# A change to a kernel

A Trainium2 kernel in raw Bass. Each change is traced through the code before it is run; then its result is given, and at the end why.

## The inputs

From the reference program:

~~~python
D_MODEL = 1024
BATCH = 1
SEQ = 512
DEPTH = 1
DEC_BATCH = 8
DEC_SEQ = 8
PAST_LEN = 2048
PAGE_SIZE = 128
SSM_WIDTH = D_MODEL // 2
SSM_GROUP = 16
SSM_GROUPS = SSM_WIDTH // SSM_GROUP
SSM_STATE = 64
DT_MIN = 0.001
DT_MAX = 0.1
SWA_HEADS = 8
SWA_KV_HEADS = 2
SWA_REP = SWA_HEADS // SWA_KV_HEADS
SWA_HEAD_DIM = 64
SWA_WIDTH = SWA_HEADS * SWA_HEAD_DIM
SWA_KV_WIDTH = SWA_KV_HEADS * SWA_HEAD_DIM
WINDOW = 128
REL_BUCKETS = 32
REL_MAX_DIST = 128
MEM_TOKENS = 256
MEM_HEADS = 4
MEM_HEAD_DIM = 128
MEM_WIDTH = MEM_HEADS * MEM_HEAD_DIM
N_BRANCHES = 3
IN_SPLITS = (SSM_WIDTH, SWA_WIDTH, SWA_KV_WIDTH, SWA_KV_WIDTH, MEM_WIDTH)
IN_COLS = sum(IN_SPLITS) + N_BRANCHES * D_MODEL
N_EXPERT_GROUPS = 4
EXPERTS_PER_GROUP = 8
N_EXPERTS = N_EXPERT_GROUPS * EXPERTS_PER_GROUP
TOP_K_IN_GROUP = 2
D_EXPERT = D_MODEL // 4
EPS = 1e-6
NEG_INF = -1e30
kernel_name = 'hybrid_s5_swa_sink_memx_hmoe_step'
~~~

The reference program's inputs, by name, type and shape:

~~~text
x_prompt: float32 [1, 512, 1024]
x_sample: float32 [8, 8, 1024]
cache_swa_k: float32 [1, 8, 128, 2, 64]
cache_swa_v: float32 [1, 8, 128, 2, 64]
state_ssm_re: float32 [1, 8, 32, 64]
state_ssm_im: float32 [1, 8, 32, 64]
cache_mem_k: float32 [1, 8, 256, 4, 128]
cache_mem_v: float32 [1, 8, 256, 4, 128]
mem_prompt: float32 [1, 256, 1024]
norm1_g: float32 [1, 1024]
w_in: float32 [1, 1024, 4864]
lam_re: float32 [1, 32, 64]
lam_im: float32 [1, 32, 64]
log_dt: float32 [1, 32]
bm_re: float32 [1, 32, 64, 16]
bm_im: float32 [1, 32, 64, 16]
cm_re: float32 [1, 32, 16, 64]
cm_im: float32 [1, 32, 16, 64]
d_skip: float32 [1, 512]
w_glu: float32 [1, 512, 512]
b_glu: float32 [1, 512]
sinks: float32 [1, 8]
rel_table: float32 [32, 8]
mem_norm_g: float32 [1, 1024]
w_mem_kv: float32 [1, 1024, 1024]
w_br_ssm: float32 [1, 512, 1024]
w_br_swa: float32 [1, 512, 1024]
w_br_mem: float32 [1, 512, 1024]
w_out: float32 [1, 1024, 1024]
norm2_g: float32 [1, 1024]
w_rg: float32 [1, 1024, 4]
b_rg: float32 [1, 4]
w_rexp: float32 [1, 1024, 32]
b_rexp: float32 [1, 32]
w_e_gate: float32 [1, 32, 1024, 256]
w_e_up: float32 [1, 32, 1024, 256]
w_e_down: float32 [1, 32, 256, 1024]
final_norm_g: float32 [1024]
~~~

## The kernel

This version passes the check below. Parts that the changes do not touch are left out, as marked.

~~~python
from contextlib import ExitStack
# ... lines 2 to 7 stand in the diff
ACT = mybir.ActivationFunctionType
AX = mybir.AxisListType.X
P = 128
D = 1024
KT = D // P
NP_, NB, NQ = 512, 8, 8
T = NP_ + NB * NQ
TT = 5
ROWS = [128, 128, 128, 128, 64]
TH = T // 2
G, CH, ST = 32, 16, 64
L = 8
NC = T // L
PC = NP_ // L
MEM, MH = 256, 4
MEM_SCALE = float(128) ** -0.5
# ... lines 24 to 30 stand in the diff
NBLOCKS = 34
RING = 4
EPS = 1e-6
TWO_PI_A, TWO_PI_B, TWO_PI_C = 6.28125, 0.0019354820251464844, -1.7484555314695172e-07
MAGIC = 12582912.0
O_W = 0
O_X = 8192
O_TH = 12800
O_Z = 17408
O_O = 19712
# ... lines 41 to 45 left out
O_RS = 30784
O_ID = 31360
O_ONE = 31488
O_SM = 31616
# ... lines 50 to 55 stand in the diff
S_A8 = 640
S_SC = 768
S_ST = 896
A_VT, A_Y, A_UC, A_TAIL = O_A, O_A + 4096, O_A + 8704, O_A + 12800
# ... lines 60 to 65 left out
A_MK, A_MV = O_A, O_A + 2048
A_MKV, A_KMT, A_SB, A_SKT = O_A + 4096, O_A + 6144, O_A + 7168, O_A + 7440
A_SC, A_PT, A_BI, A_SV, A_SVN, A_QZ = O_A + 8528, O_A + 10576, O_A + 12624, O_A + 14672, O_A + 15696, O_A + 16720
A_THG = O_A + 8704
O_QZS = A_QZ
O_QM = O_O + 2304
A_WG = O_A
M_X2 = O_X
M_X2T = O_X + 2048
M_G2, M_GF, M_WR, M_BR = O_TH, O_TH + 1024, O_TH + 2048, O_TH + 2336
# ... lines 76 to 85 stand in the diff
    return _at[0] - n
# ... lines 87 to 93 stand in the diff
def plan_jobs():
    jobs = ["ssq"] + [f"u{t}" for t in range(TT)] + [f"kv{t}" for t in range(TT)] + ["kT"]
    jobs += [f"q{m}" for m in range(4)] + [f"K{i}" for i in range(8)]
    jobs += [f"VT{i}" for i in range(4)] + [f"U{i}" for i in range(4)] + [f"B{i}" for i in range(4)]
    jobs += [f"g0{d}" for d in range(8)] + [f"qm{m}" for m in range(4)] + [f"Y{i}" for i in range(4)]
    jobs += [f"g{j}" for j in range(EARLY)]
    jobs += [f"Z{i}" for i in range(4)] + ["ssqm"] + [f"mm{i}" for i in range(4)] + ["kmT"]
# ... lines 101 to 111 left out
    return {j: i for i, j in enumerate(jobs)}
# ... lines 113 to 117 left out
FILL = [2, 2, 1, 1, 1, 1, 2, 1, 1, 2, 2, 2, 2, 2, 2, 0]
def pieces_at(step):
    first = sum(FILL[:step])
    return PIECES[first:first + FILL[step]] if step < len(FILL) else PIECES[first:]
# ... lines 122 to 128 left out
def build(nc, small, ssm, h0, xT, x, memT, wstream, wexp, bias, sbias, skT, sv, mkT, mv, cache_k, cache_v,
          const, rows, wr, out_y, out_kvp, out_mem, out_sk, out_sv, out_ssm):
    u_d = nc.dram_tensor("u_rows", [T, 512], F32)
    k_d = nc.dram_tensor("k_pad", [G, CH, 240], F32)
# ... lines 133 to 146 stand in the diff
        ps_ready = sem("ps_ready")
        ps_free = [sem(f"ps_free{i}") for i in range(4)]
        vec_step, act_step, pool_step = sem("vec_step"), sem("act_step"), sem("pool_step")
        w_ready = [sem(f"w_ready{i}") for i in range(RING)]
        w_used = sem("w_used")
        ld = {n: sem("ld_" + n) for n in ("small", "ssm", "xT", "const", "h0", "memT", "bias", "samp", "svn", "uc", "T",
                                          "x", "rows", "wr", "tab", "tb")}
        x_sq, ones_set, xn_ready = sem("x_sq"), sem("ones_set"), sem("xn_ready")
        u_sb, kv_sb, kT_sb, q_sb = sem("u_sb"), sem("kv_sb"), sem("kT_sb"), sem("q_sb")
        u_out, kvs_out, kz_out = sem("u_out"), sem("kvs_out"), sem("kz_out")
        exp_ssm, trig, ang_ready, par_ready = sem("exp_ssm"), sem("trig"), sem("ang_ready"), sem("par_ready")
        zero_set, y_built, vt_built = sem("zero_set"), sem("y_built"), sem("vt_built")
        ks_sb, vt_sb, ug_sb, b_sb = sem("ks_sb"), sem("vt_sb"), sem("ug_sb"), sem("b_sb")
        scan, scanned = sem("scan"), sem("scanned")
        yc_sb, gelu_in, gelu_th, zc_ready, z_sb = sem("yc_sb"), sem("gelu_in"), sem("gelu_th"), sem("zc_ready"), sem("z_sb")
        qm_sb, memn, memsq, mkv_sb, kmT_sb, thg_sb, zz_ready = (sem(n) for n in (
            "qm_sb", "memn", "memsq", "mkv_sb", "kmT_sb", "thg_sb", "zz_ready"))
        qz_ready, qzs_ready = sem("qz_ready"), sem("qzs_ready")
        stat_ready, exp_ready, p_ready, pt_ready, o_sb = (sem(n) for n in (
            "stat_ready", "exp_ready", "p_ready", "pt_ready", "o_sb"))
        ldmk, ldmv = [sem("ldmk0"), sem("ldmk1")], [sem("ldmv0"), sem("ldmv1")]
        gate_sb, gate_used, h_ready = sem("gate_sb"), sem("gate_used"), sem("h_ready")
        ss2, x2_ready, x2T_sb, lg_sb, gate_d, gate_e, m_onehot, rk_sb, slot_ready, tab_set, idx_ready = (
            sem(n) for n in ("ss2", "x2_ready", "x2T_sb", "lg_sb", "gate_d", "gate_e", "m_onehot", "rk_sb",
                             "slot_ready", "tab_set", "idx_ready"))
        xg_clear = sem("xg_clear")
        scat = sem("scat")
        mk_used, mv_used, t_ready, svn_ready, up_sb, ms_ready, root_ready = sem("mk_used"), sem("mv_used"), sem("t_ready"), sem("svn_ready"), sem("up_sb"), sem("ms_ready"), sem("root_ready")
        k_out = [sem(f"k_out{i}") for i in range(4)]
# ... lines 176 to 186 stand in the diff
        def pair(job):
            return J[job] % 4
        def filled(eng, job):
            eng.wait_ge(ps_ready, J[job] + 1)
        def free_count(job):
            return J[job] // 4 + 1
# ... lines 193 to 198 stand in the diff
            eng.wait_ge(idx_ready, 1)
            return eng.value_load(at(M_IDX + 256 + OVER, (1, 1), pn=1).bitcast(I32), min_val=0, max_val=OVER)
        class Chain:
            def __init__(self, eng, step):
                self.eng, self.step, self.count, self.last = eng, step, {}, None
            def do(self, ins, to=None, value=None):
                to = self.step if to is None else to
                ins.then_inc(to, 1)
                self.count[id(to)] = self.count.get(id(to), 0) + 1
                self.last = (to, self.count[id(to)] if value is None else value)
            def free(self, ins, job):
                self.do(ins, ps_free[pair(job)], free_count(job))
            def settle(self):
                self.eng.wait_ge(*self.last)
        @block.sync
        def _(sp):
            for s in range(RING):
                sp.dma_start(at(O_W + s * WB, (1, WB)), wstream[s]).then_inc(w_ready[s], 16)
            with sp.Fori(1, NBLOCKS // RING) as r:
                for s in range(RING):
                    sp.wait_ge(w_used, r * RING + (s + 1 - RING))
                    sp.dma_start(at(O_W + s * WB, (1, WB)), wstream[r * RING + s]).then_inc(w_ready[s], 16)
# ... lines 221 to 252 stand in the diff
            def take(job):
                if J[job] >= 4:
                    pe.wait_ge(ps_free[pair(job)], J[job] // 4)
            def weights():
# ... lines 257 to 259 left out
                return O_W + (b % RING) * WB
# ... lines 261 to 265 left out
            def mm(*a, **kw):
                return signed(nc.tensor.matmul(*a, **kw))
            def turn_tile(*a):
                return signed(nc.tensor.transpose(*a))
            def columns(job, w, wstep, src, kts):
                take(job)
                p = pair(job)
                for half in range(2):
                    for kt in range(kts):
                        last = mm(pat(p, half * 512, (1, TH)), at(w + kt * wstep, (1, 128)),
                                  at(src + kt * T + half * TH, (1, TH)), start=(kt == 0), stop=(kt == kts - 1))
                return last
            def rows_of(job, off, w, wn, n, src, t, kts=KT, wstep=None, srcw=T):
                wstep = wn if wstep is None else wstep
                R = ROWS[t]
                for kt in range(kts):
                    last = mm(pat(pair(job), off, (1, n), pn=R), at(src + kt * srcw + t * 128, (1, R)),
                              at(w + kt * wstep, (1, n)), start=(kt == 0), stop=(kt == kts - 1))
# ... lines 284 to 312 left out
            for m in range(4):
                if m % 2 == 0:
                    w = weights()
                columns(f"q{m}", w + (m % 2) * 128, 256, O_X, KT).then_inc(ps_ready, 1)
# ... lines 317 to 350 left out
            for d in range(8):
                if d % 2 == 0:
                    w = weights()
                columns(f"g0{d}", w + (d % 2) * 128, 256, O_X, KT).then_inc(ps_ready, 1)
                if d % 2:
                    owed.append((w_used, 1))
            for m in range(4):
                if m % 2 == 0:
                    w = weights()
                columns(f"qm{m}", w + (m % 2) * 128, 256, O_X, KT).then_inc(ps_ready, 1)
# ... lines 361 to 364 left out
            for i in range(4):
                take(f"Y{i}")
                for n in range(8):
                    g = 8 * i + n
                    dst = pat(pair(f"Y{i}"), n * 128, (1, 128), pn=NC)
# ... lines 370 to 372 left out
            for j in range(EARLY):
                if j % 2 == 0:
                    w = weights()
                columns(f"g{j}", w + (j % 2) * 128, 256, O_X, KT).then_inc(ps_ready, 1)
# ... lines 377 to 468 left out
            def outputs(n):
# ... lines 470 to 485 left out
                elif kind == "ws":
                    pe.wait_ge(ld["svn"], 16)
                    pe.wait_ge(svn_ready, 16)
                    for kv in range(2):
                        for bb in range(NB):
                            dst = pat(p, kv * 256 + bb * 32, (1, 32), pn=64)
# ... lines 492 to 516 left out
            def piece(name):
# ... lines 518 to 521 left out
                if kind == "g":
                    half = "ab".index(name[-1])
# ... lines 524 to 527 left out
                else:
                    src = {"c": O_Z, "p": O_O + n // 8 * 2304}[kind]
# ... lines 530 to 538 left out
                done = 0
# ... lines 540 to 559 left out
            for b in range(4):
# ... lines 561 to 564 left out
                owed.append((w_used, 1))
            for t in range(TT):
# ... lines 567 to 569 left out
                for kt in range(KT):
                    last = turn_tile(pat(pair(f"x2T{t}"), kt * 128, (1, R)),
                                               at(M_X2 + (t % 2) * 1024 + kt * 128, (1, 128), pn=R),
# ... lines 573 to 578 left out
                for kt in range(KT):
                    last = mm(pat(pair(f"lg{t}"), 0, (1, 36), pn=R), at(M_X2T + (t % 2) * 1024 + kt * 128, (1, R)),
                              at(M_WR + kt * 36, (1, 36)), start=(kt == 0), stop=(kt == KT - 1))
# ... lines 582 to 585 left out
            for t in range(TT + 1):
                R = ROWS[t] if t < TT else 128
                srcs = list(range(t)) + ([t] if t < TT else [])
                for n, s in enumerate(srcs):
                    K = ROWS[s]
                    lhs = at(R_TRI, (1, R), pn=K) if s == t else at(O_ONE, (1, R), pn=K)
                    last = mm(pat(p, t * 32, (1, 32), pn=R), lhs, at(R_M + s * 32, (1, 32), pn=K),
                              start=(n == 0), stop=(n == len(srcs) - 1))
# ... lines 594 to 639 stand in the diff
                last_job = max(j for j in J.values() if j % 4 == i)
                pe.wait_ge(ps_free[i], last_job // 4 + 1)
            def blocks(r0, r1):
                turn_rows(r0, 0)
                for k in range(4):
                    body(r0, k, first=(k == 0))
                if r1 - r0 > 2:
                    with pe.Fori(r0 + 1, r1 - 1) as r:
                        for k in range(4):
                            body(r, k)
                for k in range(4):
                    body(r1 - 1, k, last=(k == 3))
                turn_hidden(r1 - 1, 3)
                down(r1 - 1, 3)
            blocks(0, NE // 4)
            with pe.If(overflow(pe) > 0):
                blocks(NE // 4, BLK // 4)
        @block.scalar
        def _(act):
            c = Chain(act, act_step)
            fn = nc.scalar.activation
            act.dma_start(at(O_X, (1, KT * T)), xT).then_inc(ld["xT"], 16)
            act.dma_start(at(O_SM, (1, N_SMALL)), small).then_inc(ld["small"], 16)
            act.dma_start(at(O_TH, (1, 2048)), ssm).then_inc(ld["ssm"], 16)
            act.dma_start(at(O_ID, (1, 128)), const[:, 0:128]).then_inc(ld["const"], 16)
            act.wait_ge(ld["small"], 16)
            fn(at(O_SM + S_T, (1, 32)), at(O_SM + S_LD, (1, 32)), ACT.Exp).then_inc(exp_ssm, 1)
            act.wait_ge(ld["xT"], 16)
            fn(at(A_Y, (1, KT * T)), at(O_X, (1, KT * T)), ACT.Square).then_inc(x_sq, 1)
            act.wait_ge(ang_ready, 1)
            fn(at(O_SM + S_T + 32, (1, 32)), at(O_SM + S_T + 64, (1, 32)), ACT.Exp).then_inc(exp_ssm, 1)
            fn(at(O_SM + S_T + 96, (1, 64)), at(O_SM + S_T + 160, (1, 64)), ACT.Sin).then_inc(trig, 1)
            roots = [0]
            def root(ap):
                roots[0] += 1
                act.wait_ge(ms_ready, roots[0])
                fn(ap, ap, ACT.Sqrt).then_inc(root_ready, 1)
# ... lines 677 to 710 left out
            for i in range(4):
# ... lines 712 to 714 left out
                fn(at(A_GL + (i % 2) * 1024, (1, 1024), pn=NC), at(A_GL + (i % 2) * 1024, (1, 1024), pn=NC), ACT.Tanh,
                   scale=0.7978845608028654).then_inc(gelu_th, 1)
# ... lines 717 to 732 left out
            fn(at(A_MV, (1, KT * MEM)), at(A_MK, (1, KT * MEM)), ACT.Square).then_inc(memsq, 1)
# ... lines 734 to 746 left out
            def exponentials(n):
# ... lines 748 to 752 left out
                if kind in ("w", "ws"):
# ... lines 754 to 757 left out
                    fn(at(stat(n, 4), (1, 4)), at(stat(n, 2), (1, 4)), ACT.Exp).then_inc(exp_ready, 1)
# ... lines 759 to 799 left out
            def gate_half(name):
                j, half = int(name[1:-1]), "ab".index(name[-1])
# ... lines 802 to 804 left out
                c.free(fn(at(gate_slot(j) + half * TH, (1, TH)), pat(pair(name), 0, (1, TH)), ACT.Tanh, scale=0.5), name)
                if half:
# ... lines 807 to 820 left out
            def copy_x2T(t):
# ... lines 822 to 824 left out
                copy_out(f"x2T{t}", at(M_X2T + (t % 2) * 1024, (128, KT), (1, R)),
                         pat(pair(f"x2T{t}"), 0, (128, KT), (1, R)), x2T_sb)
            for t in range(TT):
                R = ROWS[t]
                act.wait_ge(h_ready, 15 + t + 1)
                fn(at(M_JUNK, (1, D), pn=R), at(O_H + t * D, (1, D), pn=R), ACT.Square,
                   accum_out=at(R_SS + t, (1, 1), pn=R)).then_inc(ss2, 1)
                root(at(R_SS + t, (1, 1), pn=R))
                if t >= 1:
                    copy_x2T(t - 1)
            copy_x2T(TT - 1)
# ... lines 836 to 865 stand in the diff
            for t in range(TT):
                R = ROWS[t]
                act.wait_ge(y_done, 2 * t + 1)
                fn(at(M_JUNK, (1, D), pn=R), at(O_H + t * D, (1, D), pn=R), ACT.Square,
# ... lines 870 to 872 left out
        def _(dve):
            c = Chain(dve, vec_step)
            v = nc.vector
            def sm(k, n=32, p0=0, pn=P):
                return at(O_SM + S_T + 32 * k, (1, n), p0=p0, pn=pn)
            def op(ins, settle=True):
                c.do(ins)
                if settle:
                    c.settle()
# ... lines 882 to 895 left out
            op(v.tensor_scalar(sm(8), sm(7), 1.0 / 6.283185307179586, MAGIC, ALU.mult, ALU.add))
# ... lines 897 to 907 left out
            for kt in range(KT):
                ins = v.scalar_tensor_tensor(at(O_X + kt * T, (1, T)), at(O_X + kt * T, (1, T)),
# ... lines 910 to 916 left out
            pr, pi = O_PW, O_PW + 288
# ... lines 918 to 971 left out
            for hf in range(2):
                dims = ((144, 16), (CH, 9), (1, CH))
                g0 = 16 * hf
                dst = at(A_Y + g0 * 144, *dims)
# ... lines 976 to 979 left out
                ins = v.tensor_tensor(at(A_Y + g0 * 144, (1, 2304)), at(A_Y + g0 * 144, (1, 2304)), at(tmp, (1, 2304)), ALU.add)
# ... lines 981 to 985 left out
            for hf in range(2):
                dims = ((128, 16), (CH, L), (1, CH))
# ... lines 988 to 992 left out
                ins = v.tensor_tensor(at(O_O + g0 * 128, (1, 2048)), at(O_O + g0 * 128, (1, 2048)), at(tmp, (1, 2048)), ALU.add)
# ... lines 994 to 1047 left out
            def advance(src, dst, k):
                v.tensor_tensor(at(t1, (64, 2), (32, 2), (1, G)), at(O_SM + S_A8, (64, 2), (32, 2), (1, G)),
                                at(A_S + src, (0, 2), (CS, 2), (1, G)), ALU.mult).then_inc(scan, 1)
# ... lines 1051 to 1062 left out
            for n in range(NB):
                src, dst = (64 + n) * G, (73 + n) * G
# ... lines 1065 to 1092 left out
            for kt in range(KT):
                ins = v.scalar_tensor_tensor(at(A_MK + kt * MEM, (1, MEM)), at(A_MK + kt * MEM, (1, MEM)),
# ... lines 1095 to 1097 left out
            ins = v.scalar_tensor_tensor(at(O_Z, (1, 4 * T)), at(A_THG, (1, 4 * T)), 1.0, at(O_Z, (1, 4 * T)), ALU.add, ALU.mult)
# ... lines 1099 to 1102 left out
            def maxima(n):
# ... lines 1104 to 1108 left out
                if kind in ("w", "ws"):
# ... lines 1110 to 1117 left out
                    else:
# ... lines 1119 to 1121 left out
                        for kv in range(2):
                            ins = v.scalar_tensor_tensor(at(sc + kv * 512, (256, 2), (1, keys)),
# ... lines 1124 to 1218 left out
            for t in range(TT):
# ... lines 1220 to 1224 left out
                if t >= 2:
                    dve.wait_ge(x2_out[t % 2], 16 * (t // 2))
# ... lines 1227 to 1243 left out
            op(v.tensor_tensor(at(R_OG, (4, n5), (1, 4)), at(R_IOTA, (0, n5), (1, 4)), at(R_GX, (1, n5), (0, 4)), ALU.is_equal))
            op(v.tensor_tensor(at(R_TM, (32, n5), (8, 4), (1, 8)), at(R_LG + 4, (36, n5), (8, 4), (1, 8)),
                               at(R_OG, (4, n5), (1, 4), (0, 8)), ALU.mult))
            op(v.tensor_reduce(at(R_EP, (8, n5), (1, 8)), at(R_TM, (32, n5), (1, 8), (8, 4)), AX, ALU.add))
# ... lines 1248 to 1250 left out
            for t in range(n5):
                op(v.max_index(at(R_IX + 8 * t, (1, 8)).bitcast(U32), at(R_EM + 8 * t, (1, 8)), at(R_EP + 8 * t, (1, 8))), False)
            c.do(v.tensor_tensor(at(R_ED, (1, n5)), at(R_EM + 1, (8, n5)), at(R_EM, (8, n5)), ALU.subtract), gate_d)
            c.settle()
            op(v.tensor_copy(at(R_EK, (n5, 2), (1, n5)), at(R_IX, (1, 2), (8, n5)).bitcast(U32)))
            op(v.scalar_tensor_tensor(at(R_EK, (n5, 2), (1, n5)), at(R_GX, (0, 2), (1, n5)), 8.0, at(R_EK, (n5, 2), (1, n5)),
                                      ALU.mult, ALU.add))
            op(v.tensor_tensor(at(R_MK, (32, 2 * n5), (1, 32)), at(R_IOTA, (0, 2 * n5), (1, 32)),
                               at(R_EK, (1, 2 * n5), (0, 32)), ALU.is_equal))
            c.do(v.tensor_tensor(at(R_M, (1, 32 * n5)), at(R_MK, (1, 32 * n5)), at(R_MK + 32 * n5, (1, 32 * n5)), ALU.add), m_onehot)
            dve.wait_ge(gate_e, 2)
            op(v.tensor_reduce(at(R_W0, (1, n5)), at(R_GE, (4, n5), (1, 4)), AX, ALU.add), False)
# ... lines 1263 to 1268 left out
            for t in range(TT + 1):
                R = ROWS[t] if t < TT else 128
                ins = v.tensor_copy(at(R_RK + 32 * t, (1, 32), pn=R), pat(pair("rk"), 32 * t, (1, 32), pn=R))
                if t < TT:
                    c.do(ins)
                else:
# ... lines 1275 to 1283 stand in the diff
            op(v.tensor_reduce(at(R_RA, (1, 10)), at(R_TM, (32, 10), (1, 32)), AX, ALU.add))
# ... lines 1285 to 1349 stand in the diff
            def combine(t):
                R = ROWS[t]
                h = at(O_H + t * D, (1, D), pn=R)
                dve.wait_ge(y_ld[t], 32)
                op(v.scalar_tensor_tensor(h, at(A_WG + t * 2048, (1, D), pn=R), at(R_W0 + t, (1, 1), pn=R), h, ALU.mult, ALU.add))
                c.do(v.scalar_tensor_tensor(h, at(A_WG + t * 2048 + D, (1, D), pn=R), at(R_W1 + t, (1, 1), pn=R), h,
                                            ALU.mult, ALU.add), y_done)
            def finish(t):
                R = ROWS[t]
                h = at(O_H + t * D, (1, D), pn=R)
                ss = at(R_SS + 8 + t, (1, 1), pn=R)
                dve.wait_ge(ssf, t + 1)
                op(v.tensor_scalar(ss, ss, 1.0 / D, EPS, ALU.mult, ALU.add))
                inverse(ss)
                c.do(v.scalar_tensor_tensor(h, h, ss, at(M_GF, (1, D), pn=R), ALU.mult, ALU.mult), y_done)
# ... lines 1365 to 1368 left out
        def _(pool):
            stores = [0]
            def store(dst, src):
                pool.dma_start(dst, src).then_inc(out_st, 16)
# ... lines 1373 to 1399 left out
            pool.dma_start(at(A_MK, (1, KT * MEM)), memT).then_inc(ld["memT"], 16)
# ... lines 1401 to 1433 left out
            for t in range(TT):
                R = ROWS[t]
                filled(pool, ("c7", "c7", "p7", "p7", "p15")[t])
                pool.dma_start(at(O_H + t * D, (1, D), pn=R), x[t * 128:t * 128 + R, :]).then_inc(ld["x"], 16)
            pool.wait_ge(gate_used, 16)
            pool.dma_start(at(M_G2, (1, 2048)), bass.AP(rows.tensor, rows.offset, [[0, P], [1, 2048]])).then_inc(ld["rows"], 16)
            pool.dma_start(at(M_WR, (1, 324)), wr).then_inc(ld["wr"], 16)
# ... lines 1441 to 1452 stand in the diff
                pool.dma_start(x2_d[t * 128:t * 128 + R, :], at(M_X2 + (t % 2) * 1024, (1, D), pn=R)).then_inc(x2_out[t % 2], 16)
            pool.wait_ge(slot_ready, 1)
            pool.wait_ge(tab_set, 16)
            for k in range(2):
                for t in range(TT):
                    R = ROWS[t]
                    pool.indirect_dma_start(
# ... lines 1460 to 1484 stand in the diff
                gather(i0 // 4, 1)
# ... lines 1486 to 1491 stand in the diff
                for s in range(2):
                    pool.wait_ge(y_sent[s], 16 * (i1 // 2))
            blocks(0, NE)
            with pool.If(overflow(pool) > 0):
                blocks(NE, BLK)
            for t in range(TT):
                R = ROWS[t]
                for k in range(2):
                    pool.dma_start(at(A_WG + t * 2048 + k * D, (1, D), pn=R),
                                   y_d[k * T + t * 128:k * T + t * 128 + R, :]).then_inc(y_ld[t], 16)
            for t in range(TT):
                R = ROWS[t]
                pool.wait_ge(y_done, 2 * t + 2)
                store(out_y[t * 128:t * 128 + R, :], at(O_H + t * D, (1, D), pn=R))
            pool.wait_ge(out_st, 16 * stores[0])
def columns_block(w, cols):
    w = w[:, cols]
    return w.reshape(-1, P, w.shape[1]).transpose(1, 0, 2).reshape(P, -1)
def kernel(**inputs):
# ... lines 1511 to 1534 left out
    at = np.cumsum([0, 512, 512, 256, 512])
# ... lines 1536 to 1556 left out
    wexp = cat([gu, dn], axis=2)
# ... lines 1558 to 1598 left out
~~~

## The check

Each version is built for the chip and then run in the instruction-level simulator with its race detector on. The run must end, and the outputs must be finite and agree with the reference within bounds. A version can fail by a data race, a semaphore race, a deadlock, NaN or inf, wrong values, a read of memory that it has not written, or a refusal by the build. The simulator fills memory that was never written with NaN and refuses most reads of bytes that still belong to an earlier tile.

## Change 1, to the kernel above

~~~diff
--- before.py
+++ after.py
@@ -2,6 +2,7 @@
 import concourse.bass as bass
 from concourse import mybir
 F32 = mybir.dt.float32
+F32R = mybir.dt.float32r
 U32 = mybir.dt.uint32
 I32 = mybir.dt.int32
 ALU = mybir.AluOpType
@@ -24,7 +25,8 @@
 SWA_SCALE = 0.125
 NE, DE = 32, 256
 PAIRS = 2 * T
-OVER = 8
+RB = 64
+OVER = 20
 BLK = NE + OVER
 NOROW = 4096
 WB = 2048
@@ -50,6 +52,7 @@
 O_PW = 32640
 O_A = 34368
 WORDS = 53136
+REGIONS = [(0, O_TH), (O_TH, O_A), (O_A, WORDS)]
 S_LR, S_LI, S_LD, S_G1, S_GM, S_BG, S_DS, S_SK, S_SS = 0, 32, 64, 96, 104, 112, 116, 148, 156
 N_SMALL = 158
 S_T = 160
@@ -76,10 +79,15 @@
 M_R = O_TH + 2372
 M_XG, M_XGT = 22528, 24576
 M_THE, M_HID, M_HT, M_YO = 26624, 27136, 27648, 28160
+M_XGL = [M_G2, O_PW]
+M_HTL = 12288
+E_GU, E_GH, E_DL = O_A, O_A + 8192, O_A + 16384
+E_D, E_DH, E_GL = 0, 4096, 8192
+assert E_DL + 2048 <= WORDS and M_HTL + 512 <= O_TH
 M_IDX = 30208
 M_JUNK = O_PW
 A_GL = A_TAIL
-C_TRI, C_IOTA, C_PF, C_NOROW, N_CONST = 128, 256, 288, 298, 338
+C_TRI, C_IOTA, C_PF, C_NOROW, N_CONST = 128, 256, 288, 298, 298 + BLK
 _at = [M_R]
 def _take(n):
     _at[0] += n
@@ -87,7 +95,7 @@
 R_TRI, R_IOTA, R_PF, R_NOROW = _take(128), _take(32), _take(10), _take(BLK)
 R_LG, R_GP, R_GM, R_IX = _take(36 * TT), _take(8 * TT), _take(8 * TT), _take(8 * TT)
 R_GX, R_GE, R_OG, R_EP, R_EM, R_ED = _take(TT), _take(4 * TT), _take(4 * TT), _take(8 * TT), _take(8 * TT), _take(TT)
-R_EK, R_MK, R_M, R_TM, R_TM2 = _take(2 * TT), _take(64 * TT), _take(32 * TT), _take(64 * TT), _take(256)
+R_EK, R_MK, R_M, R_TM = _take(2 * TT), _take(64 * TT), _take(32 * TT), _take(32 * OVER)
 R_RK, R_NB, R_RA, R_OB, R_FL, R_OV = _take(192), _take(96), _take(10), _take(10), _take(10), _take(10)
 R_SL, R_PI, R_W0, R_W1, R_SS = _take(10), _take(10), _take(TT), _take(TT), _take(16)
 assert _at[0] <= O_Z
@@ -133,14 +141,30 @@
     kvs_d = nc.dram_tensor("kv_sample", [64, 256], F32)
     x2_d = nc.dram_tensor("xn2_rows", [T, D], F32)
     y_d = nc.dram_tensor("expert_rows", [PAIRS, D], F32)
-    tab_d = nc.dram_tensor("pair_table", [P * BLK, 1], U32)
+    tab_d = nc.dram_tensor("pair_table", [RB * BLK, 1], U32)
+    def regions(name, dtype):
+        tensors = []
+        with ExitStack() as stack:
+            for i, (start, end) in enumerate(REGIONS):
+                tensors.append(stack.enter_context(nc.sbuf_tensor(f"{name}{i}", [P, end - start], dtype)))
+        return tensors
+    sb, sr = regions("sb", F32), regions("sr", F32R)
     with ExitStack() as ctx:
         def sem(name):
             return ctx.enter_context(nc.semaphore(name))
-        sb = ctx.enter_context(nc.sbuf_tensor("sb", [P, WORDS], F32))
         ps = [ctx.enter_context(nc.psum_tensor(f"ps{i}", [P, 1024], F32)) for i in range(4)]
+        def view(tensors, off, dims, p0=0, pn=P):
+            i = next(i for i, (_, end) in enumerate(REGIONS) if off < end) if isinstance(off, int) else 2
+            start, end = REGIONS[i]
+            if isinstance(off, int):
+                assert off + sum(s * (n - 1) for s, n in dims if s > 0) < end
+            return bass.AP(tensors[i], (off - start) + p0 * (end - start), [[end - start, pn]] + [[s, n] for s, n in dims])
         def at(off, *dims, p0=0, pn=P):
-            return bass.AP(sb, p0 * WORDS + off, [[WORDS, pn]] + [[s, n] for s, n in dims])
+            return view(sb, off, dims, p0, pn)
+        def r32(off, n):
+            return view(sr, off, [(1, n)])
+        def r32t(off, n):
+            return view(sr, off, [(RB, n), (1, RB)])
         def pat(i, off, *dims, p0=0, pn=P):
             return bass.AP(ps[i], p0 * 1024 + off, [[1024, pn]] + [[s, n] for s, n in dims])
         ident = at(O_ID, (1, 128))
@@ -176,11 +200,13 @@
         x2_out = [sem(f"x2_out{i}") for i in range(2)]
         y_ld = [sem(f"y_ld{i}") for i in range(TT)]
         wg_ready = [sem(f"wg_ready{i}") for i in range(4)]
-        wd_ready = [sem(f"wd_ready{i}") for i in range(4)]
+        wd_ready = [sem(f"wd_ready{i}") for i in range(2)]
+        gu_hi, gu_lo, d_hi, d_lo = sem("gu_hi"), sem("gu_lo"), sem("d_hi"), sem("d_lo")
         xg_ready = [sem(f"xg_ready{i}") for i in range(2)]
         y_sent = [sem(f"y_sent{i}") for i in range(2)]
-        xt_ps, xgT_ready, gu_ps, th_ready, hid_ready, hT_ps, hT_ready, y_ps, y_copied = (
-            sem(n) for n in ("xt_ps", "xgT_ready", "gu_ps", "th_ready", "hid_ready", "hT_ps", "hT_ready", "y_ps", "y_copied"))
+        xt_ps, xT_hi, xT_lo, gu_ps, th_ready, hid_ready, hT_ps, hT_hi, hT_lo, y_ps, y_copied = (
+            sem(n) for n in ("xt_ps", "xT_hi", "xT_lo", "gu_ps", "th_ready", "hid_ready", "hT_ps", "hT_hi", "hT_lo",
+                             "y_ps", "y_copied"))
         ssf, y_done = sem("ssf"), sem("y_done")
         out_st = sem("out_st")
         block = ctx.enter_context(nc.Block())
@@ -193,6 +219,9 @@
         def wait_pos(eng, sem_, r, k, d):
             if not isinstance(r, int) or 4 * r + k + d > 0:
                 eng.wait_ge(sem_, r * 4 + (k + d))
+        def wait_half(eng, sem_, r, k, d):
+            if not isinstance(r, int) or 8 * r + 2 * k + d > 0:
+                eng.wait_ge(sem_, r * 8 + (2 * k + d))
         def gate_slot(j):
             return O_UG + j * T if j < EARLY else O_PW + (j % 3) * T
         def overflow(eng):
@@ -221,32 +250,35 @@
             for b in range(NBLOCKS // RING * RING, NBLOCKS):
                 sp.wait_ge(w_used, b + 1 - RING)
                 sp.dma_start(at(O_W + (b % RING) * WB, (1, WB)), wstream[b]).then_inc(w_ready[b % RING], 16)
-            def gate_up(e, s):
-                sp.dma_start(at(A_WG + s * 4096, (1, 4096)), wexp[e, :, 0:4096]).then_inc(wg_ready[s], 16)
-            def down(e, s):
-                sp.dma_start(at(O_W + s * WB, (1, WB)), wexp[e, :, 4096:6144]).then_inc(wd_ready[s], 16)
+            def gate_up(e, k, c):
+                sp.dma_start(at(E_GU + (k % 2) * 4096 + c * 2048, (1, 2048)), wexp[e, :, c * 2048:c * 2048 + 2048])\
+                    .then_inc(wg_ready[k % 2 * 2 + c], 16)
+            def down(e, k):
+                sp.dma_start(at(E_D + (k % 2) * 2048, (1, 2048)), wexp[e, :, 4096:6144]).then_inc(wd_ready[k % 2], 16)
+            def load(e, r, k):
+                for c in range(2):
+                    wait_half(sp, gu_lo, r, k, c - 3)
+                    gate_up(e, k, c)
+                wait_pos(sp, d_lo, r, k, -1)
+                down(e, k)
             filled(sp, f"O{len(UNITS) - 1}")
             sp.wait_ge(out_st, 16 * 7)
             sp.wait_ge(o_sb, len(UNITS))
-            for s in range(4):
-                gate_up(s, s)
+            for k in range(2):
+                gate_up(k, k, 0)
+                gate_up(k, k, 1)
             sp.wait_ge(w_used, NBLOCKS)
-            for s in range(4):
-                down(s, s)
+            for k in range(2):
+                down(k, k)
+            for k in range(2, 4):
+                load(k, 0, k)
             with sp.Fori(1, NE // 4) as r:
-                for s in range(4):
-                    sp.wait_ge(gu_ps, r * 4 + (s - 3))
-                    gate_up(r * 4 + s, s)
-                    sp.wait_ge(y_ps, r * 4 + (s - 3))
-                    down(r * 4 + s, s)
+                for k in range(4):
+                    load(r * 4 + k, r, k)
             with sp.If(overflow(sp) > 0):
                 for j in range(OVER):
                     e = sp.value_load(at(M_IDX + 256 + j, (1, 1), pn=1).bitcast(I32), min_val=0, max_val=NE - 1)
-                    i = NE + j
-                    sp.wait_ge(gu_ps, i - 3)
-                    gate_up(e, i % 4)
-                    sp.wait_ge(y_ps, i - 3)
-                    down(e, i % 4)
+                    load(e, (NE + j) // 4, (NE + j) % 4)
         @block.tensor
         def _(pe):
             blocks_taken = [0]
@@ -594,46 +626,51 @@
             last.then_inc(ps_ready, 1)
             def turn_rows(r, k):
                 pe.wait_ge(xg_ready[k % 2], 32 * r + 16 * (k // 2 + 1))
-                wait_pos(pe, xgT_ready, r, k, 0)
+                wait_pos(pe, xT_lo, r, k, 0)
                 for kt in range(KT):
-                    last = turn_tile(pat(0, kt * 128, (1, 128)), at(M_XG + (k % 2) * 1024 + kt * 128, (1, 128)),
-                                               ident)
+                    last = turn_tile(pat(0, kt * 128, (1, 128)), at(M_XG + (k % 2) * 1024 + kt * 128, (1, 128)), ident)
                 last.then_inc(xt_ps, 1)
-            def gate_up(r, k, kts):
-                if kts[0] == 0:
-                    pe.wait_ge(wg_ready[k], 16 * r + 16)
-                    wait_pos(pe, xgT_ready, r, k, 1)
+            def gate_up(r, k, low):
+                xh, xl, dst = M_XGT + (k % 2) * 1024, M_XGL[k % 2], pat(1, (k % 2) * 512, (1, 512), pn=RB)
+                if not low:
+                    wait_pos(pe, xT_lo, r, k, 1)
                     wait_pos(pe, hid_ready, r, k, -1)
-                for kt in kts:
-                    last = mm(pat(1, (k % 2) * 512, (1, 512)), at(M_XGT + (k % 2) * 1024 + kt * 128, (1, 128)),
-                              at(A_WG + k * 4096 + kt * 512, (1, 512)), start=(kt == 0), stop=(kt == KT - 1))
-                if kts[-1] == KT - 1:
+                for kt in range(KT):
+                    if kt % 4 == 0:
+                        wait_half(pe, gu_lo if low else gu_hi, r, k, 1 + kt // 4)
+                    for src, w in ((xh, E_GL),) if low else ((xh, E_GH + (k % 2) * 4096), (xl, E_GH + (k % 2) * 4096)):
+                        last = mm(dst, r32(src + kt * RB, RB), r32(w + kt * 512, 512),
+                                  start=(not low and kt == 0 and src == xh), stop=(low and kt == KT - 1))
+                if low:
                     last.then_inc(gu_ps, 1)
             def turn_hidden(r, k):
                 wait_pos(pe, hid_ready, r, k, 1)
-                wait_pos(pe, hT_ready, r, k, 0)
+                wait_pos(pe, hT_lo, r, k, 0)
                 for c in range(2):
-                    last = turn_tile(pat(2, c * 128, (1, 128)), at(M_HID + (k % 2) * 256 + c * 128, (1, 128)),
-                                               ident)
+                    last = turn_tile(pat(2, c * 128, (1, 128)), at(M_HID + (k % 2) * 256 + c * 128, (1, 128)), ident)
                 last.then_inc(hT_ps, 1)
             def down(r, k):
-                pe.wait_ge(wd_ready[k % 4], 16 * r + 16)
-                wait_pos(pe, hT_ready, r, k, 1)
+                wait_pos(pe, hT_lo, r, k, 1)
+                wait_pos(pe, d_hi, r, k, 1)
                 wait_pos(pe, y_copied, r, k, 0)
-                for half in range(2):
-                    for c in range(2):
-                        last = mm(pat(3, half * 512, (1, 512)), at(M_HT + (k % 2) * 256 + c * 128, (1, 128)),
-                                  at(O_W + (k % 4) * WB + c * 1024 + half * 512, (1, 512)), start=(c == 0), stop=(c == 1))
+                hh, hl, wh = M_HT + (k % 2) * 256, M_HTL + (k % 2) * 256, E_DH + (k % 2) * 2048
+                for n, (src, w) in enumerate(((hh, wh), (hl, wh), (hh, E_DL))):
+                    if n == 2:
+                        wait_pos(pe, d_lo, r, k, 1)
+                    for half in range(2):
+                        for c in range(2):
+                            last = mm(pat(3, half * 512, (1, 512), pn=RB), r32(src + c * RB, RB),
+                                      r32(w + c * 1024 + half * 512, 512), start=(n == 0 and c == 0), stop=(n == 2 and c == 1))
                 last.then_inc(y_ps, 1)
             def body(r, k, first=False, last=False):
                 pr, pk = (r, k - 1) if k else (r - 1, 3)
                 nr, nk = (r, k + 1) if k < 3 else (r + 1, 0)
-                gate_up(r, k, range(0, 4))
+                gate_up(r, k, False)
                 if not first:
                     turn_hidden(pr, pk)
                 if not last:
                     turn_rows(nr, nk)
-                gate_up(r, k, range(4, 8))
+                gate_up(r, k, True)
                 if not first:
                     down(pr, pk)
             for i in range(4):
@@ -836,30 +873,52 @@
             act.wait_ge(gate_d, 1)
             fn(at(R_GE, (1, 20)), at(R_GE, (1, 20)), ACT.Exp).then_inc(gate_e, 1)
             fn(at(R_ED, (1, 5)), at(R_ED, (1, 5)), ACT.Exp).then_inc(gate_e, 1)
+            def high_gate_up(r, k, h):
+                act.wait_ge(wg_ready[k % 2 * 2 + h], 32 * r + 16 * (k // 2 + 1))
+                wait_pos(act, gu_ps, r, k, -1)
+                o = (k % 2) * 4096 + h * 2048
+                fn(r32(E_GH + o, 2048), at(E_GU + o, (1, 2048)), ACT.Copy).then_inc(gu_hi, 1)
+            def high_down(r, k):
+                act.wait_ge(wd_ready[k % 2], 32 * r + 16 * (k // 2 + 1))
+                wait_pos(act, y_ps, r, k, -1)
+                fn(r32(E_DH + (k % 2) * 2048, 2048), at(E_D + (k % 2) * 2048, (1, 2048)), ACT.Copy).then_inc(d_hi, 1)
             def rows_turned(r, k):
                 wait_pos(act, xt_ps, r, k, 1)
                 wait_pos(act, gu_ps, r, k, -1)
-                fn(at(M_XGT + (k % 2) * 1024, (1, 1024)), pat(0, 0, (1, 1024)), ACT.Copy).then_inc(xgT_ready, 1)
+                fn(r32t(M_XGT + (k % 2) * 1024, KT), pat(0, 0, (128, KT), (1, RB)), ACT.Copy).then_inc(xT_hi, 1)
+            def hidden_turned(r, k):
+                wait_pos(act, hT_ps, r, k, 1)
+                wait_pos(act, y_ps, r, k, -1)
+                fn(r32t(M_HT + (k % 2) * 256, 2), pat(2, 0, (128, 2), (1, RB)), ACT.Copy).then_inc(hT_hi, 1)
             def gate(r, k):
                 wait_pos(act, gu_ps, r, k, 1)
                 wait_pos(act, hid_ready, r, k, -1)
-                fn(at(M_THE + (k % 2) * 256, (1, 256)), pat(1, (k % 2) * 512, (1, 256)), ACT.Tanh, scale=0.5)\
+                fn(at(M_THE + (k % 2) * 256, (1, 256), pn=RB), pat(1, (k % 2) * 512, (1, 256), pn=RB), ACT.Tanh, scale=0.5)\
                     .then_inc(th_ready, 1)
-            def body(r, k, last=False):
+            def body(r, k, first=False, last=False):
+                pr, pk = (r, k - 1) if k else (r - 1, 3)
                 nr, nk = (r, k + 1) if k < 3 else (r + 1, 0)
+                high_down(r, k)
+                if not first:
+                    hidden_turned(pr, pk)
                 if not last:
+                    high_gate_up(nr, nk, 0)
                     rows_turned(nr, nk)
+                    high_gate_up(nr, nk, 1)
                 gate(r, k)
             def blocks(r0, r1):
+                for h in range(2):
+                    high_gate_up(r0, 0, h)
                 rows_turned(r0, 0)
                 for k in range(4):
-                    body(r0, k)
+                    body(r0, k, first=(k == 0))
                 if r1 - r0 > 2:
                     with act.Fori(r0 + 1, r1 - 1) as r:
                         for k in range(4):
                             body(r, k)
                 for k in range(4):
                     body(r1 - 1, k, last=(k == 3))
+                hidden_turned(r1 - 1, 3)
             blocks(0, NE // 4)
             with act.If(overflow(act) > 0):
                 blocks(NE // 4, BLK // 4)
@@ -1275,9 +1334,12 @@
                     c.free(ins, "rk")
             op(v.memset(at(R_RK + 32 * 4, (1, 32), p0=64, pn=64), 0.0))
             cnt, nb, inc, ovo = R_RK + 160, R_NB, R_NB + 32, R_NB + 64
-            op(v.tensor_scalar(at(nb, (1, 32)), at(cnt, (1, 32)), 128.0, None, ALU.is_gt))
-            for th in (256.0, 384.0, 512.0):
-                op(v.scalar_tensor_tensor(at(nb, (1, 32)), at(cnt, (1, 32)), th, at(nb, (1, 32)), ALU.is_gt, ALU.add))
+            def whole(dst, src, n, less):
+                op(v.tensor_scalar(at(dst, (1, n)), at(src, (1, n)), 1.0 / RB, -(less + RB / 2 - 0.5) / RB, ALU.mult, ALU.add))
+                op(v.tensor_scalar(at(dst, (1, n)), at(dst, (1, n)), MAGIC, None, ALU.add))
+                op(v.tensor_scalar(at(dst, (1, n)), at(dst, (1, n)), MAGIC, None, ALU.subtract))
+            whole(nb, cnt, 32, 1)
+            op(v.tensor_scalar(at(nb, (1, 32)), at(nb, (1, 32)), 0.0, None, ALU.max))
             op(v.tensor_tensor_scan(at(inc, (1, 32)), at(O_ONE, (1, 32)), at(nb, (1, 32)), 0.0, ALU.mult, ALU.add))
             op(v.tensor_tensor(at(ovo, (1, 32)), at(inc, (1, 32)), at(nb, (1, 32)), ALU.subtract))
             op(v.tensor_tensor(at(R_TM, (160, 2), (1, 160)), at(R_MK, (160, 2), (1, 160)), at(R_RK, (0, 2), (1, 160)), ALU.mult))
@@ -1285,65 +1347,86 @@
             op(v.tensor_tensor(at(R_TM, (32, 10), (1, 32)), at(R_MK, (32, 10), (1, 32)), at(ovo, (0, 10), (1, 32)), ALU.mult))
             op(v.tensor_reduce(at(R_OB, (1, 10)), at(R_TM, (32, 10), (1, 32)), AX, ALU.add), False)
             ra, ob, fl, ov, ek = (at(o, (1, 10)) for o in (R_RA, R_OB, R_FL, R_OV, R_EK))
-            op(v.tensor_scalar(ov, ra, 128.0, None, ALU.is_ge))
-            op(v.tensor_copy(fl, ov))
-            for th in (256.0, 384.0, 512.0):
-                op(v.scalar_tensor_tensor(fl, ra, th, fl, ALU.is_ge, ALU.add))
+            whole(R_FL, R_RA, 10, 0)
+            op(v.tensor_scalar(ov, fl, 1.0, None, ALU.is_ge), False)
             op(v.tensor_tensor(ob, ob, fl, ALU.add))
             op(v.tensor_scalar(ob, ob, float(NE - 1), None, ALU.add))
             op(v.tensor_tensor(ob, ob, ek, ALU.subtract))
             op(v.tensor_tensor(ob, ob, ov, ALU.mult))
             op(v.tensor_tensor(ob, ob, ek, ALU.add))
-            op(v.scalar_tensor_tensor(ra, fl, -128.0, ra, ALU.mult, ALU.add))
+            op(v.scalar_tensor_tensor(ra, fl, -float(RB), ra, ALU.mult, ALU.add))
             op(v.scalar_tensor_tensor(ra, ra, float(BLK), ob, ALU.mult, ALU.add))
             op(v.tensor_copy(at(R_SL, (1, 10)).bitcast(U32), ra), False)
             c.do(v.tensor_copy(at(R_PI, (1, 10)).bitcast(U32), at(R_PF, (1, 10))), slot_ready)
-            op(v.tensor_tensor(at(R_TM, (32, 8), (1, 32)), at(ovo, (0, 8), (1, 32)), at(R_IOTA, (1, 8), (0, 32)), ALU.is_le), False)
-            op(v.tensor_tensor(at(R_TM2, (32, 8), (1, 32)), at(inc, (0, 8), (1, 32)), at(R_IOTA, (1, 8), (0, 32)), ALU.is_gt))
-            op(v.tensor_tensor(at(R_TM, (1, 256)), at(R_TM, (1, 256)), at(R_TM2, (1, 256)), ALU.mult))
-            op(v.tensor_tensor(at(R_TM, (32, 8), (1, 32)), at(R_TM, (32, 8), (1, 32)), at(R_IOTA, (0, 8), (1, 32)), ALU.mult))
-            op(v.tensor_reduce(at(R_TM2, (1, 8)), at(R_TM, (32, 8), (1, 32)), AX, ALU.add))
-            op(v.tensor_copy(at(M_IDX + 256, (1, OVER)).bitcast(I32), at(R_TM2, (1, OVER))), False)
+            op(v.tensor_tensor(at(R_TM, (32, OVER), (1, 32)), at(inc, (0, OVER), (1, 32)), at(R_IOTA, (1, OVER), (0, 32)), ALU.is_le))
+            op(v.tensor_reduce(at(R_TM, (1, OVER)), at(R_TM, (32, OVER), (1, 32)), AX, ALU.add))
+            op(v.tensor_scalar(at(R_TM, (1, OVER)), at(R_TM, (1, OVER)), float(NE - 1), None, ALU.min))
+            op(v.tensor_copy(at(M_IDX + 256, (1, OVER)).bitcast(I32), at(R_TM, (1, OVER))), False)
             c.do(v.tensor_copy(at(M_IDX + 256 + OVER, (1, 1)).bitcast(I32), at(inc + 31, (1, 1))), idx_ready)
             dve.wait_ge(ld["tb"], 16)
             tb, tf, tg = M_IDX, M_IDX + 64, M_IDX + 128
-            op(v.tensor_copy(at(tf, (1, BLK)), at(tb, (1, BLK)).bitcast(U32)))
-            op(v.tensor_scalar(at(tg, (1, BLK)), at(tf, (1, BLK)), float(T), -float(T), ALU.is_ge, ALU.mult))
-            op(v.tensor_tensor(at(tf, (1, BLK)), at(tf, (1, BLK)), at(tg, (1, BLK)), ALU.add))
-            c.do(v.tensor_copy(at(tg, (1, BLK)).bitcast(U32), at(tf, (1, BLK))), idx_ready)
+            def ids(o):
+                return at(o, (1, BLK), pn=RB)
+            op(v.tensor_copy(ids(tf), ids(tb).bitcast(U32)))
+            op(v.tensor_scalar(ids(tg), ids(tf), float(T), -float(T), ALU.is_ge, ALU.mult))
+            op(v.tensor_tensor(ids(tf), ids(tf), ids(tg), ALU.add))
+            c.do(v.tensor_copy(ids(tg).bitcast(U32), ids(tf)), idx_ready)
             def hidden(r, k):
                 wait_pos(dve, th_ready, r, k, 1)
-                g, u = pat(1, (k % 2) * 512, (1, 256)), pat(1, (k % 2) * 512 + 256, (1, 256))
-                th, hid = at(M_THE + (k % 2) * 256, (1, 256)), at(M_HID + (k % 2) * 256, (1, 256))
+                g, u = pat(1, (k % 2) * 512, (1, 256), pn=RB), pat(1, (k % 2) * 512 + 256, (1, 256), pn=RB)
+                th, hid = at(M_THE + (k % 2) * 256, (1, 256), pn=RB), at(M_HID + (k % 2) * 256, (1, 256), pn=RB)
                 v.scalar_tensor_tensor(th, th, 1.0, g, ALU.add, ALU.mult).then_inc(t_ready, 1)
                 wait_pos(dve, t_ready, r, k, 1)
                 wait_pos(dve, hT_ps, r, k, -1)
                 v.tensor_tensor(hid, th, u, ALU.mult).then_inc(hid_ready, 1)
+            def low_gate_up(r, k, h):
+                wait_half(dve, gu_hi, r, k, 1 + h)
+                if h == 0:
+                    wait_pos(dve, gu_ps, r, k, 0)
+                o = (k % 2) * 4096 + h * 2048
+                v.tensor_tensor(r32(E_GL + h * 2048, 2048), at(E_GU + o, (1, 2048)), r32(E_GH + o, 2048).bitcast(F32),
+                                ALU.subtract).then_inc(gu_lo, 1)
+            def rows_turned(r, k):
+                wait_pos(dve, xT_hi, r, k, 1)
+                v.tensor_tensor(r32t(M_XGL[k % 2], KT), pat(0, 0, (128, KT), (1, RB)), r32t(M_XGT + (k % 2) * 1024, KT).bitcast(F32),
+                                ALU.subtract).then_inc(xT_lo, 1)
             def hidden_turned(r, k):
-                wait_pos(dve, hT_ps, r, k, 1)
-                wait_pos(dve, y_ps, r, k, -1)
-                v.tensor_copy(at(M_HT + (k % 2) * 256, (1, 256)), pat(2, 0, (1, 256))).then_inc(hT_ready, 1)
+                wait_pos(dve, hT_hi, r, k, 1)
+                v.tensor_tensor(r32t(M_HTL + (k % 2) * 256, 2), pat(2, 0, (128, 2), (1, RB)), r32t(M_HT + (k % 2) * 256, 2).bitcast(F32),
+                                ALU.subtract).then_inc(hT_lo, 1)
             def result(r, k):
                 wait_pos(dve, y_ps, r, k, 1)
                 prev = 32 * r + 16 * (k // 2)
                 if not (isinstance(prev, int) and prev <= 0):
                     dve.wait_ge(y_sent[k % 2], prev)
-                v.tensor_copy(at(M_YO + (k % 2) * 1024, (1, 1024)), pat(3, 0, (1, 1024))).then_inc(y_copied, 1)
-            def body(r, k, first=False):
-                pr, pk = (r, k - 1) if k else (r - 1, 3)
-                if not first:
-                    hidden_turned(pr, pk)
+                v.tensor_copy(at(M_YO + (k % 2) * 1024, (1, 1024), pn=RB), pat(3, 0, (1, 1024), pn=RB)).then_inc(y_copied, 1)
+            def body(r, k, done=4, last=False):
+                p1, p2 = [(r, k - n) if k >= n else (r - 1, k - n + 4) for n in (1, 2)]
+                nr, nk = (r, k + 1) if k < 3 else (r + 1, 0)
+                if done >= 2:
+                    result(*p2)
+                low_gate_up(r, k, 0)
+                if done >= 1:
+                    hidden_turned(*p1)
+                low_gate_up(r, k, 1)
+                if not last:
+                    rows_turned(nr, nk)
                 hidden(r, k)
-                if not first:
-                    result(pr, pk)
             def blocks(r0, r1):
+                rows_turned(r0, 0)
                 for k in range(4):
-                    body(r0, k, first=(k == 0))
-                with dve.Fori(r0 + 1, r1) as r:
-                    for k in range(4):
-                        body(r, k)
+                    body(r0, k, done=k)
+                if r1 - r0 > 2:
+                    with dve.Fori(r0 + 1, r1 - 1) as r:
+                        for k in range(4):
+                            body(r, k)
+                for k in range(4):
+                    body(r1 - 1, k, last=(k == 3))
+                result(r1 - 1, 2)
                 hidden_turned(r1 - 1, 3)
                 result(r1 - 1, 3)
+            dve.wait_ge(x2_out[0], 48)
+            dve.wait_ge(x2_out[1], 32)
             blocks(0, NE // 4)
             with dve.If(overflow(dve) > 0):
                 blocks(NE // 4, BLK // 4)
@@ -1441,12 +1524,14 @@
             pool.dma_start(at(R_TRI, (1, N_CONST - 128)), const[:, 128:N_CONST]).then_inc(ld["rows"], 16)
             pool.wait_ge(ld["rows"], 32)
             c = Chain(pool, pool_step)
-            c.do(nc.gpsimd.tensor_copy(at(M_IDX, (1, BLK)).bitcast(U32), at(R_NOROW, (1, BLK))))
+            c.do(nc.gpsimd.tensor_copy(at(M_IDX, (1, BLK), pn=RB).bitcast(U32), at(R_NOROW, (1, BLK), pn=RB)))
             c.settle()
-            pool.dma_start(tab_d[:, :].rearrange("(p b) o -> p (b o)", b=BLK), at(M_IDX, (1, BLK)).bitcast(U32))\
+            pool.dma_start(tab_d[:, :].rearrange("(p b) o -> p (b o)", b=BLK), at(M_IDX, (1, BLK), pn=RB).bitcast(U32))\
                 .then_inc(tab_set, 16)
             filled(pool, f"w3{TT - 1}")
             nc.gpsimd.memset(at(M_XG, (1, 2048)), 0.0).then_inc(xg_clear, 1)
+            pool.wait_ge(xg_clear, 1)
+            nc.gpsimd.memset(at(M_HID, (1, 512), p0=RB, pn=P - RB), 0.0).then_inc(xg_clear, 1)
             for t in range(TT):
                 R = ROWS[t]
                 pool.wait_ge(x2_ready, t + 1)
@@ -1460,25 +1545,31 @@
                         out=tab_d[:, :], out_offset=bass.IndirectOffsetOnAxis(at(R_SL + k * TT + t, (1, 1), pn=R).bitcast(U32), 0),
                         in_=at(R_PI + k * TT + t, (1, 1), pn=R).bitcast(U32), in_offset=None).then_inc(scat, 16)
             pool.wait_ge(scat, 160)
-            pool.dma_start(at(M_IDX, (1, BLK)).bitcast(U32), tab_d[:, :].rearrange("(p b) o -> p (b o)", b=BLK))\
+            pool.dma_start(at(M_IDX, (1, BLK), pn=RB).bitcast(U32), tab_d[:, :].rearrange("(p b) o -> p (b o)", b=BLK))\
                 .then_inc(ld["tb"], 16)
             pool.wait_ge(idx_ready, 2)
             pool.wait_ge(x2_out[0], 48)
             pool.wait_ge(x2_out[1], 32)
-            pool.wait_ge(xg_clear, 1)
+            pool.wait_ge(xg_clear, 2)
             def gather(r, k):
                 i = 4 * r + k
                 wait_pos(pool, xt_ps, r, k, -1)
                 pool.indirect_dma_start(
-                    out=at(M_XG + (k % 2) * 1024, (1, D)), out_offset=None, in_=x2_d[:, :],
-                    in_offset=bass.IndirectOffsetOnAxis(at(M_IDX + 128 + i, (1, 1)).bitcast(U32), 0),
+                    out=at(M_XG + (k % 2) * 1024, (1, D), pn=RB), out_offset=None, in_=x2_d[:, :],
+                    in_offset=bass.IndirectOffsetOnAxis(at(M_IDX + 128 + i, (1, 1), pn=RB).bitcast(U32), 0),
                     bounds_check=T - 1, oob_is_err=False).then_inc(xg_ready[k % 2], 16)
+            def low_down(r, k):
+                wait_pos(pool, d_hi, r, k, 1)
+                wait_pos(pool, y_ps, r, k, 0)
+                o = (k % 2) * 2048
+                nc.gpsimd.tensor_tensor(r32(E_DL, 2048), at(E_D + o, (1, 2048)), r32(E_DH + o, 2048).bitcast(F32),
+                                        ALU.subtract).then_inc(d_lo, 1)
             def scatter(r, k):
                 i = 4 * r + k
                 wait_pos(pool, y_copied, r, k, 1)
                 pool.indirect_dma_start(
-                    out=y_d[:, :], out_offset=bass.IndirectOffsetOnAxis(at(M_IDX + i, (1, 1)).bitcast(U32), 0),
-                    in_=at(M_YO + (k % 2) * 1024, (1, D)), in_offset=None,
+                    out=y_d[:, :], out_offset=bass.IndirectOffsetOnAxis(at(M_IDX + i, (1, 1), pn=RB).bitcast(U32), 0),
+                    in_=at(M_YO + (k % 2) * 1024, (1, D), pn=RB), in_offset=None,
                     bounds_check=PAIRS - 1, oob_is_err=False).then_inc(y_sent[k % 2], 16)
             def blocks(i0, i1):
                 gather(i0 // 4, 0)
@@ -1486,6 +1577,7 @@
                 for i in range(i0, i1):
                     if i + 2 < i1:
                         gather((i + 2) // 4, (i + 2) % 4)
+                    low_down(i // 4, i % 4)
                     if i > i0:
                         scatter((i - 1) // 4, (i - 1) % 4)
                 scatter(i1 // 4 - 1, 3)
~~~

### Trace

1. Hunks in order.
 - F32R is added. `RB = 64`, `OVER = 20`, BLK = 52. REGIONS splits SBUF in three. New buffers: M_XGL, M_HTL, E_GU, E_GH, E_DL, E_D, E_DH, E_GL. N_CONST = 350, R_TM has 640 words, R_TM2 goes.
 - tab_d gets RB*BLK rows. sb and sr are float32 and float32r tensors over the same bytes, through `view`, `r32`, `r32t`.
 - Semaphores gu_hi, gu_lo, d_hi, d_lo, xT_hi, xT_lo, hT_hi, hT_lo replace xgT_ready and hT_ready; wd_ready shrinks to 2.
 - SP loads expert weights in two slots, gate/up in halves.
 - PE runs split matmuls with 64 output rows.
 - ACT makes high parts, DVE and Pool low parts. DVE lags `result` by two blocks.
 - Routing arithmetic changes to 64-row blocks. Pool clears half of M_HID; table, gather and scatter use 64 partitions.

2. Space. Regions hold 12800 + 21568 + 18768 = 53136 words, 212544 bytes, within the limit of about 208 KiB. `regions` closes its stack before returning, so "sr" takes the bytes that "sb" gave back, in the same sizes and order. Both stacks are closed before instructions are written, and the handles are only used for APs. R_ scratch: 222 + 300 + 130 + 1130 + 328 + 46 = 2156 from 15172, so 17328 ≤ O_Z 17408. M_IDX reaches 30208+277 = 30485, under O_RS. E_DL + 2048 ends at 52800.

3. Does any printed access cross a region? The O_X load ends at 12800 exactly; M_HTL is 12288..12544 in region 0; O_PW+512 = 33152 in region 1. Register offsets go to region 2, where the scan's A_S is expected; its definition is left out.

4. Routing. `whole(nb, cnt, 32, 1)` rounds (cnt-32.5)/64: cnt 64 gives 0.492 → 0, cnt 65 gives 0.508 → 1, cnt 0 gives -1, raised by the max. Rank floor: (63-31.5)/64 → 0, (64-31.5)/64 → 1. Most extra blocks: 18 would need over 1152 pairs, so 17 < 20. Slot NE-1+ovo+fl is at most 48 of 52. The expert of overflow block j counts inc ≤ j, capped at 31. The in-place reduce writes word j while unread groups begin at 32(j+1), so nothing unread is hit. Unsettled ops (`ov`, R_OB) are followed by settles that include their counts before use. NOROW 4096 and 4096-576 = 3520 are both beyond their bounds checks.

5. Host const: 350 columns match 128+32+10+52 = 222 after column 128. The lines that fill it are left out.

6. SP slots, with p = 4r+k. E_GU half c for block p waits gu_lo ≥ 2p+c-3. For p=2, c=0 that is 1, the low part of (0,0), which itself waited on gu_hi. E_D waits d_lo ≥ p-1, which for p=2 is low_down(0). wg_ready counts 32r+16(k//2+1): p=2 → 32, p=30 → 256. One DMA per semaphore is in flight, since each reload follows the consumption of the last.

7. High and low buffers.
 - E_GH slot for p is rewritten after gu_ps ≥ p-1, so block p-2 is finished, DVE's read included because PE waited gu_lo.
 - E_GL waits gu_ps ≥ p at h=0.
 - E_DH waits y_ps ≥ p-1.
 - E_DL waits y_ps ≥ p, so down(p-1) has finished reading.
 - M_XGT and M_XGL follow gu_ps ≥ p-1, the latter through xT_hi. M_HT and M_HTL follow y_ps in the same way.

8. PSUM. pat(0): ACT reads, then DVE after xT_hi, then PE overwrites after xT_lo ≥ p. pat(1) alternates banks, and PE waits hid_ready ≥ p-1. pat(2) is guarded by hT_lo ≥ p, pat(3) by y_copied ≥ p. Start falls on the first high matmul and stop on the last low one; transposes in between write other banks, so the zero region, which the Trainium skill gives as the whole bank by written quadrants, does not reach the open group.

9. Operand rules: DVE's subtractions from PSUM have one PSUM input each; Pool's low_down is SBUF only. The f32r operands of matmul are all written through r32/r32t outputs. Stationary 128×64 gives 64 output partitions, as `pn=RB` says. Shapes 8×64 and 2×64 agree on both sides.

10. First writes onto old bytes. E_GL covers M_X2 and M_X2T: DVE waits x2_out 48 and 32 for the stores (t=0,2,4 and t=1,3), and it already took PE's rk result after the logits. M_XGL[0] covers M_G2, read by DVE's own x2 work, which x2_ready and those DMAs follow. M_XGL[1] covers M_JUNK, whose squares ended before the root waits. E_DH lies in the weight ring; ACT gets there after wd_ready, hence after `w_used, NBLOCKS`. E_DL covers A_QZ, which PE read before `filled(sp, O…)`, chained by wd_ready and d_hi.

11. Are partitions 64..127 of M_HID read unwritten? PE transposes all 128. Pool memsets them and waits xg_clear 2 before any gather; PE waits xg_ready before any of this. M_XG is zeroed whole, so unfetched rows hold zeros.

12. Deadlock, middle p, with bodies up to p-1 done. PE high(p) needs xT_lo p+1 and gu_hi 2p+2, from body p-1. turn_hidden(p-1) needs hid_ready p. turn_rows(p+1) needs gather(p+1), which Pool issues after scatter(p-3); that needs result(p-3) from DVE body p-1. low(p) needs DVE low(p,1), behind hidden_turned(p-1), which needs ACT after PE's turn_hidden(p-1), issued before low(p). ACT high_down(p) needs load(p), whose d_lo p-1 is low_down(p-2). PE down(p-1) needs y_copied p-1 from result(p-2) at the start of DVE body p, and d_lo p from low_down(p-1). Pool's scatter(p-1) needs result(p-1) in DVE body p+1, whose y_ps p comes from PE body p. No cycle.

13. First and last trips. p=0: ACT and DVE do the parts of block 0 ahead of the body; DVE `done=k` skips results until k=2. End: body(7,3) does result(7,1), then result(7,2), hidden_turned(7,3), result(7,3); ACT's last hidden_turned and PE's last turn and down match. Overflow at p=32: xg_ready[0] needs 272, sixteen gathers plus one; Fori(9,12) has matching bounds on all engines.

14. Tail: pool loads A_WG over E_GU/E_GH after y_sent, which follows the last y_copied and y_ps, hence all readers. M_JUNK in the final squares follows y_done.

15. For the overflow blocks' experts SP now makes 20 `value_load` calls in place of 8. No printed line bounds the registers; that stays an unknown of the build, as does the aliasing of sb and sr.

16. No printed line yields a failure. The riskiest new access is the single E_GL buffer over M_X2/M_X2T, closed by `wait_pos(dve, gu_ps, r, k, 0)` and the x2_out waits. The forecast is that the version passes, with the leftover risk in the build.

Verdict before the run: it passes the check (chance of passing: 77 in 100).

### Result

The version passed the check.

## Why change 1 passed

A near version failed with a data race:

~~~text
RaceCondition: Serialization hazard (Pool instruction with Q7 core 4 writing SBUF partitions 64-79 then Pool instruction with Q7 core 0 writing SBUF partitions 64-79): the earlier instruction is Pool instruction #70 and engine Pool is only synchronized with Pool instructions through #68 when the current instruction issues; two Q7 cores both reading, or both writing, the same 16 SBUF partitions at the same time can corrupt data and hang the Pool engine (seen on trn2 hardware). Make the Pool engine wait for the earlier instruction's completion before it issues the current one.
Earlier instruction:
[cut]
~~~

From that version to this one:

~~~diff
--- before.py
+++ after.py
@@ -1531,4 +1531,5 @@
             filled(pool, f"w3{TT - 1}")
             nc.gpsimd.memset(at(M_XG, (1, 2048)), 0.0).then_inc(xg_clear, 1)
+            pool.wait_ge(xg_clear, 1)
             nc.gpsimd.memset(at(M_HID, (1, 512), p0=RB, pn=P - RB), 0.0).then_inc(xg_clear, 1)
             for t in range(TT):
~~~

The riskiest place is the pair of Pool clears. `nc.gpsimd.memset(at(M_XG, (1, 2048)), 0.0)` starts at partition 0, so Q7 core 4 writes partitions 64-79. The new memset of `M_HID` has `p0=RB`, that is 64. Pool compute cores are counted from the operand's start partition, so there core 0 writes partitions 64-79. The bytes differ, but two cores would be writing the same 16 partitions.

The rule comes from the message: two cores both reading or both writing the same 16 partitions at once can corrupt data and hang the Pool engine. The Trainium skill's GPSIMD page adds that consecutive Pool instructions are no barrier between cores. Queue order therefore does not close it.

`pool.wait_ge(xg_clear, 1)` closes it: it waits for the first memset's own increment before the second is issued. The near version lacks exactly that line, and its message names Pool instruction #70, with Pool synchronized only through #68, and cores 4 and 0 on 64-79. The part of it shown here prints neither operands nor names; the one differing line makes the two memsets the pair.

The later `pool.wait_ge(xg_clear, 2)` then covers the second memset before the `low_down` subtractions, whose operands start at partition 0. The simulator pass shows nothing about a chip run; that is not run.

The trace in hindsight. The pass was forecast, but no step examined the line that the near version lacks. Step 11 came nearest: it counted `xg_clear` to 2 yet never asked whether the two memsets may overlap on different cores.

Step 11 is false in "unfetched rows hold zeros": `M_XG` is cleared once, so after the first use of a slot an out-of-bounds row can keep an earlier gather's row. That is harmless, since `bounds_check=PAIRS - 1` drops its output.

Step 3 is false in "M_HTL is 12288..12544": slot 1 starts at 12544, and its 128 words end at 12672, still in region 0.

Step 13 is false in "on all engines": only PE, ACT and DVE have the loop `Fori(9,12)`. SP runs the overflow blocks in `for j in range(OVER)` and Pool in `for i in range(i0, i1)`, both unrolled; they cover the same blocks, so no harm follows.

Steps 3 and 5 touched left-out lines (`A_S`, the host const). The pass settles step 15's doubts on the registers and on the `sb`/`sr` aliasing for this build.

To carry over. When a Pool compute instruction is added with a start partition other than that of the Pool instruction before it, map both to Q7 cores from their own starts.
